# A change to a kernel

A Trainium2 kernel in raw Bass. Each change is traced through the code before it is run; then its result is given, and at the end why.

## The inputs

From the reference program:

~~~python
D_MODEL = 1024
BATCH = 1
SEQ = 512
DEPTH = 1
HEAD_DIM = 64
NSA_HEADS = 8
NSA_KV_HEADS = 2
NSA_GROUP = NSA_HEADS // NSA_KV_HEADS
CMP_LEN = 32
CMP_STRIDE = 16
CMP_HID = 128
SLC_LEN = 64
SLC_TOPN = 16
WINDOW = 512
DSA_HEADS = 8
DSA_KV_RANK = 128
IDX_HEADS = 8
IDX_DIM = 64
DSA_TOPK_MAX = 256
N_EXPERTS = 32
MOE_TOPK = 4
D_EXPERT = 1024
SWIGLU_LIMIT = 7.0
SWIGLU_ALPHA = 1.702
REL_BUCKETS = 32
REL_MAX_DIST = 128
N_BIAS_HEADS = NSA_HEADS + DSA_HEADS
Q_BLOCK = 128
MOE_ROW_BLOCK = 128
NORM_EPS = 1e-6
NEG = -1e30
kernel_name = 'hybrid_nsa_dsa_moe_block'
_drawn_inputs = setup_inputs
def setup_inputs(seed: int = 0) -> dict:
    key = jax.random.key(seed)
    ks = jax.random.split(key, 32)
    L, D, dk = DEPTH, D_MODEL, HEAD_DIM
    d_in = sum(_in_widths())
    f32 = jnp.float32
    def nrm(k, shape, scale):
        return jax.random.normal(k, shape, f32) * scale
    def gain(k, n):
        return 1.0 + 0.02 * jax.random.normal(k, (L, n), f32)
    return {
        'x': jax.random.normal(ks[0], (BATCH, SEQ, D), f32),
        'attn_norm': gain(ks[1], D),
        'w_in': nrm(ks[2], (L, D, d_in), D ** -0.5),
        'nsa_q_norm': gain(ks[3], dk),
        'nsa_k_norm': gain(ks[4], dk),
        'cmp_k_pe': nrm(ks[5], (L, CMP_LEN, dk), 0.1),
        'cmp_k_w1': nrm(ks[6], (L, CMP_LEN * dk, CMP_HID), (CMP_LEN * dk) ** -0.5),
        'cmp_k_b1': nrm(ks[7], (L, CMP_HID), 0.01),
        'cmp_k_w2': nrm(ks[8], (L, CMP_HID, dk), CMP_HID ** -0.5),
        'cmp_v_pe': nrm(ks[9], (L, CMP_LEN, dk), 0.1),
        'cmp_v_w1': nrm(ks[10], (L, CMP_LEN * dk, CMP_HID), (CMP_LEN * dk) ** -0.5),
        'cmp_v_b1': nrm(ks[11], (L, CMP_HID), 0.01),
        'cmp_v_w2': nrm(ks[12], (L, CMP_HID, dk), CMP_HID ** -0.5),
        'dsa_kv_norm': gain(ks[13], DSA_KV_RANK),
        'dsa_w_uk': nrm(ks[14], (L, DSA_KV_RANK, dk), DSA_KV_RANK ** -0.5),
        'dsa_w_uv': nrm(ks[15], (L, DSA_KV_RANK, dk), DSA_KV_RANK ** -0.5),
        'dsa_q_norm': gain(ks[16], dk),
        'dsa_k_norm': gain(ks[17], dk),
        'w_branch_a': nrm(ks[18], (L, NSA_HEADS * dk, D), (NSA_HEADS * dk) ** -0.5),
        'w_branch_b': nrm(ks[19], (L, DSA_HEADS * dk, D), (DSA_HEADS * dk) ** -0.5),
        'w_out': nrm(ks[20], (L, D, D), D ** -0.5),
        'rel_bias': nrm(ks[21], (REL_BUCKETS, N_BIAS_HEADS), 0.2),
        'ffn_norm': gain(ks[22], D),
        'w_router': nrm(ks[23], (L, D, N_EXPERTS), D ** -0.5),
        'b_router': nrm(ks[24], (L, N_EXPERTS), 0.01),
        'w_gate_up': nrm(ks[25], (L, N_EXPERTS, D, 2 * D_EXPERT), D ** -0.5),
        'b_gate_up': nrm(ks[26], (L, N_EXPERTS, 2 * D_EXPERT), 0.01),
        'w_down': nrm(ks[27], (L, N_EXPERTS, D_EXPERT, D), D_EXPERT ** -0.5),
        'b_down': nrm(ks[28], (L, N_EXPERTS, D), 0.01),
    }
def setup_inputs(seed=0):
    import zlib
    import numpy as np
    out = dict(_drawn_inputs(seed))
    spreads = {}
    factors = {'nsa_q_norm': 4.773,
     'nsa_k_norm': 4.259,
     'cmp_k_pe': 3.171,
     'cmp_k_b1': 8.0,
     'cmp_v_b1': 24.83,
     'dsa_kv_norm': 3.247,
     'dsa_q_norm': 3.641,
     'dsa_k_norm': 6.757,
     'b_gate_up': 8.0,
     'b_down': 21.638,
     'cmp_v_pe': 2.919,
     'b_router': 2.78}
    for name, (base, spread) in spreads.items():
        noise = np.random.default_rng([zlib.crc32(name.encode()), seed]).standard_normal(out[name].shape)
        drawn = base * np.exp(spread * noise) if base else spread * noise
        out[name] = __import__('jax').numpy.asarray(drawn.astype(out[name].dtype))
    for name, factor in factors.items():
        out[name] = (out[name] * factor).astype(out[name].dtype)
    return out
~~~

## The kernel

This version passes the check below. Parts that the changes do not touch are left out, as marked.

~~~python
import math
import numpy as np
import concourse.bass as bass
from concourse import mybir
F32 = mybir.dt.float32
F32R = mybir.dt.float32r
I32 = mybir.dt.int32
U32 = mybir.dt.uint32
ALU = mybir.AluOpType
ACT = mybir.ActivationFunctionType
AX = mybir.AxisListType
P = 128
S = 512
NT = S // P
D = 1024
DC = D // P
HD = 64
NH = 8
N_CMP = (S - 32) // 16 + 1
# ... lines 20 to 23 left out
EPS = 1e-6
NE = 32
TOPK = 4
BLOCK_ROWS = 128
SLOTS = S // BLOCK_ROWS
N_PAIRS = S * TOPK
PAD_PAIR = 4096
KB = 1024
def bias_one_hot():
    m = np.arange(5 * P)
    rel = (S - 1) - m
    n = np.maximum(rel, 0)
# ... lines 36 to 42 left out
def pre_moe(nc, io, sb, sem, bank, mem):
    ident, flip = mem["ident"], mem["flip"]
# ... lines 45 to 47 left out
    stat = sb("stat", [P, 4, 32], 17.75)
# ... lines 49 to 102 left out
    oT_lo = sb("oT_lo", [P, 8, S], 188, F32R)
    sig = sb("sig", [P, 2, NT, 512], 108)
    merged = sb("merged", [P, NT, D], 124)
    mT_hi = sb("mT_hi", [P, DC, S], 140, F32R)
    mT_lo = sb("mT_lo", [P, DC, S], 156, F32R)
    x2 = mem["x2"]
    x_loaded = [sem(f"x_loaded{t}") for t in range(NT)]
    gain_loaded, tab_loaded, small_loaded = sem("gain_loaded"), sem("tab_loaded"), sem("small_loaded")
    w_loaded = [sem(f"w_loaded{i}") for i in range(3)]
    consts_made = mem["consts_made"]
    tab_masked, vec_stored = sem("tab_masked"), sem("vec_stored")
# ... lines 114 to 119 stand in the diff
    aux_made, aux_out = sem("aux_made"), sem("aux_out")
# ... lines 121 to 130 left out
    x_reloaded, x2_made = sem("x_reloaded"), mem["x2_made"]
# ... lines 132 to 232 left out
    def pool(pl):
# ... lines 234 to 237 left out
        pl.affine_select(out=ident[:], in_=ident[:], compare_op=ALU.is_equal, fill=0.0, base=0,
                         pattern=[[-1, P]], channel_multiplier=1).then_inc(consts_made, 1)
        pl.affine_select(out=flip[:], in_=flip[:], compare_op=ALU.is_equal, fill=0.0, base=1 - P,
                         pattern=[[1, P]], channel_multiplier=1).then_inc(consts_made, 1)
        pl.affine_select(out=row_ok[:], in_=row_ok[:], compare_op=ALU.is_ge, fill=0.0, base=-31,
                         pattern=[[0, 1]], channel_multiplier=1).then_inc(consts_made, 1)
# ... lines 244 to 249 left out
            src = bass.AP(io["vec_dram"].tensor, 4 * q * 5 * P, [[1, P], [5 * P, 4], [1, S]])
# ... lines 251 to 254 left out
        for qi in range(1, NT):
            pl.wait_ge(idx_added, qi * NH)
            part = score[qi][:, qi * P:(qi + 1) * P]
            pl.affine_select(out=part, in_=part, compare_op=ALU.is_ge, fill=MASKED, base=0,
                             pattern=[[-1, P]], channel_multiplier=1).then_inc(causal_cut, 1)
# ... lines 260 to 281 left out
        def transpose(out, a):
            n = a.shape[0]
            return te.matmul(out, a, ident[0:n, 0:n], is_transpose=True, start=True, stop=True)
# ... lines 285 to 511 left out
    def scalar(ac):
        smalls = [
# ... lines 514 to 519 left out
            (k_gain[:, 4, :], io["dsa_k_norm"][0].partition_broadcast(P)),
        ] + [(k_gain[:, j, :], io["nsa_k_norm"][0].partition_broadcast(P)) for j in range(4)]
        assert len(smalls) == SMALL_LOADS
        ac.dma_start(tab[0:N_BUCKETS, :], io["rel_bias"]).then_inc(tab_loaded, 16)
        ac.dma_start(hot[:], io["bias_hot"]).then_inc(tab_loaded, 16)
        for dst, src in smalls:
            ac.dma_start(dst, src).then_inc(small_loaded, 16)
        def aux_copy(name, dst, src, func=ACT.Copy, inc=True, **kw):
            ac.wait_ge(aux_made, AUX.index(name) + 1)
            i = ac.activation(dst, src, func, **kw)
# ... lines 530 to 536 stand in the diff
            ac.wait_ge(w_loaded[u % 3], unit_loaded(u))
            if u >= 2:
                ac.wait_ge(proj_step, unit_used(u - 2))
            ac.activation(w_hi[u % 2][:, :, 0:n], w_raw[u % 3][:, :, 0:n], ACT.Copy).then_inc(w_hi_made, 1)
        for t in range(NT):
            ac.wait_ge(x_loaded[t], 16)
# ... lines 543 to 549 stand in the diff
        for j in range(8):
            t, half = j // 2, j % 2
            ac.wait_ge(hT_made, j + 1)
            ac.activation(hT_hi[:, 4 * half:4 * half + 4, t * P:(t + 1) * P],
                          bank[:, j % 4, :].rearrange("p (c q) -> p c q", c=4), ACT.Copy).then_inc(hT_hi_out, 1)
        split_unit(1)
        def wait_bank(g, t):
            ac.wait_ge(proj_step, bank_made(g, t))
        def square_rows(rows):
            ac.activation(junk[:, 0:rows.shape[1] * rows.shape[2]].rearrange("p (a b) -> p a b", a=rows.shape[1]),
                          rows, ACT.Square).then_inc(squared, 1)
        for g in range(NG):
            if g + 1 < NG:
                split_unit(2 * g + 2)
            for t in range(NT):
                wait_bank(g, t)
                b = bank[:, t, :]
                if g == G_CKV:
                    if t == 0:
                        ac.wait_ge(hT_lo_out, 8)
                    ac.activation(ckv_rows[:, t, :], b[:, 0:P], ACT.Copy).then_inc(act_step, 1)
                    ac.activation(iw[:, t, :], b[:, P:P + NH], ACT.Copy, scale=NH ** -0.5).then_inc(proj_out, 1)
                elif g == G_IQ:
                    ac.activation(iqT[:, t, :], b, ACT.Copy).then_inc(proj_out, 1)
                elif g in (G_BQ, G_AQ):
                    rows = bq_rows if g == G_BQ else aq_rows
                    ac.activation(rows[:, t * NH:(t + 1) * NH, :], b.rearrange("p (h d) -> p h d", h=NH), ACT.Copy).then_inc(proj_out, 1)
# ... lines 577 to 603 left out
            elif g == G_AQ:
# ... lines 605 to 608 left out
                root(3, NT * NH)
                ac.wait_ge(aux_made, AUX.index("bqT3") + 1)
                for n in range(N_RELU):
                    w = (n // NH + 2) * P
                    ac.wait_ge(idx_made, n + 1)
                    if n >= 2:
# ... lines 615 to 621 stand in the diff
                    aux_copy(f"aqT{c}", aqT[:, c, :], aux(f"aqT{c}"))
        ac.wait_ge(act_step, 4 + 4 + 8)
        ac.wait_ge(proj_out, 24)
        ac.activation(k_square[:], k_rows[:].rearrange("p t j d -> p (t j) d"), ACT.Square).then_inc(squared, 1)
        root(4, NT * 5)
        for kv in range(2):
            ac.wait_ge(aux_made, AUX.index("hid") + 1)
            i = ac.activation(hidT[:, kv].rearrange("p g j -> p (g j)"), aux("hid")[:, 62 * kv:62 * kv + 62],
                              ACT.Gelu_apprx_tanh, bias=b1[:, kv:kv + 1])
# ... lines 631 to 637 stand in the diff
        v = aux("kcvc")[0:N_CMP, 0:2 * P].rearrange("p (a d) -> p a d", a=4)
# ... lines 639 to 641 left out
        ac.activation(junk[0:N_CMP, 0:P].rearrange("p (a b) -> p a b", a=2), kc_rows[:], ACT.Square).then_inc(squared, 1)
        root(5, 2, N_CMP)
# ... lines 644 to 646 left out
        def move_pT(n):
# ... lines 648 to 657 left out
            ac.activation(dst, src, ACT.Copy).then_inc(pT_out, 1)
# ... lines 659 to 678 left out
        for m_, (kind, ab, c, us) in enumerate(MERGE):
# ... lines 680 to 693 left out
            if m_ == 7:
                for j in range(8):
                    t, half = j // 2, j % 2
                    ac.wait_ge(mT_made, j + 1)
                    ac.activation(mT_hi[:, 4 * half:4 * half + 4, t * P:(t + 1) * P],
                                  bank[:, j, :].rearrange("p (c q) -> p c q", c=4), ACT.Copy).then_inc(mT_hi_out, 1)
# ... lines 700 to 706 left out
    def vector(ve):
        count = [0]
        def step(instruction):
            count[0] += 1
            instruction.then_inc(dve_step, 1)
            ve.wait_ge(dve_step, count[0])
# ... lines 713 to 719 stand in the diff
            sq = junk[:, 0:a * b].rearrange("p (a b) -> p a b", a=a) if sq is None else sq
            ve.wait_ge(squared, NT - 1 + n + 1)
            step(ve.reduce_sum(stat[0:parts, 0, 0:a], sq, axis=AX.X))
            mean(n, a, b, parts)
            inverse(n, a, parts)
            step(ve.tensor_tensor(rows, rows, stat[0:parts, 3, 0:a].unsqueeze(2).to_broadcast([parts, a, b]), ALU.mult))
            ve.tensor_tensor(rows, rows, gain, ALU.mult).then_inc(normed, 1)
        def split_unit(u):
            n = unit_width(u)
# ... lines 729 to 740 stand in the diff
        ve.tensor_scalar(aq_gain[:], aq_gain[:], HD ** -0.5, None, ALU.mult).then_inc(gains_scaled, 1)
        split_unit(0)
        for j in range(8):
# ... lines 744 to 746 left out
            ve.tensor_tensor(hT_lo[v], bank[:, j % 4, :].rearrange("p (c q) -> p c q", c=4), hT_hi[v].bitcast(F32),
                             ALU.subtract).then_inc(hT_lo_out, 1)
# ... lines 749 to 800 left out
        def make_logit(n):
# ... lines 802 to 814 left out
            else:
                add = logit[n % 5][:, 0:w] if n in masks else bias_of(it)
# ... lines 817 to 819 left out
        def scale_p(n):
# ... lines 821 to 834 left out
            else:
                v = logit[n % 5][:, 0:keys(it)]
                g = 3 * it["head"] + {"sel": 1, "win": 2}.get(it["kind"], 0)
                gate = gates[:, it["qi"], g:g + 1]
# ... lines 839 to 845 left out
        for n in range(N_ITEMS + 5):
# ... lines 847 to 854 left out
            if n >= 4:
                for g, gr in enumerate(groups):
                    if gr["last"] == n - 4:
                        ve.wait_ge(o_hi_out, g + 1)
                        dst, src = o_view(oT_lo, g)
                        ve.tensor_tensor(dst, src, o_view(oT_hi, g)[0].bitcast(F32), ALU.subtract).then_inc(o_lo_out, 1)
            if n == EARLY_SPLIT:
                split_unit(P1_UNITS)
        for m_, (kind, ab, c, us) in enumerate(MERGE):
# ... lines 864 to 869 left out
            for t in range(NT):
                src = bank[:, 4 * (m_ % 2) + t, :]
                if kind == BRANCH:
                    ve.wait_ge(gate_out, 4 * (2 * c + ab) + t + 1)
                    ve.wait_ge(proj_step, bank_made(NG + m_, t))
                    if ab == 0:
                        ve.tensor_tensor(merged[:, t, cols], src, sig[:, 0, t, :], ALU.mult).then_inc(branch_out, 1)
                    else:
                        step(ve.tensor_tensor(sig[:, 1, t, :], src, sig[:, 1, t, :], ALU.mult))
                        ve.tensor_tensor(merged[:, t, cols], merged[:, t, cols], sig[:, 1, t, :], ALU.add).then_inc(branch_out, 1)
                elif kind == OUT:
# ... lines 881 to 886 stand in the diff
                    ve.wait_ge(mT_hi_out, j + 1)
                    v = (slice(None), slice(4 * half, 4 * half + 4), slice(t * P, (t + 1) * P))
                    ve.tensor_tensor(mT_lo[v], bank[:, j, :].rearrange("p (c q) -> p c q", c=4), mT_hi[v].bitcast(F32),
# ... lines 890 to 897 stand in the diff
def moe(nc, io, out, sb, sem, bank, mem):
    ident, x2 = mem["ident"], mem["x2"]
# ... lines 900 to 915 stand in the diff
    fstat = sb("fstat", [P, 4, NT], 133.25)
    onehot = sb("onehot", [P, NT, TOPK, NE], 200)
    picked = sb("picked", [P, NT, TOPK, NE], 202)
    logits = sb("logits", [P, NT, NE], 204)
    chosen = sb("chosen", [P, NT, NE], 204.5)
    place = sb("place", [P, NT, NE], 205)
    top_val = sb("top_val", [P, NT, 8], 205.5)
    top_idx = sb("top_idx", [P, NT, 8], 205.75, U32)
# ... lines 924 to 939 stand in the diff
    lo = [sb(f"lo{i}", [P, 2048], 100 + 8 * i, F32R) for i in range(SPLIT)]
    xg = [sb(f"xg{i}", [P, D], 132 + 4 * i) for i in range(2)]
# ... lines 942 to 945 left out
    sg = sb("sg", [P, D], 164)
    lin = sb("lin", [P, D], 168)
    ybuf = [sb(f"ybuf{i}", [P, D], 4 + 4 * i) for i in range(2)]
    glu = sb("glu", [P, D], 12)
    act_rows = sb("act_rows", [P, D], 200)
    pick = [sb(f"pick{i}", [2 * NE, P], 204 + 0.5 * i, F32R) for i in range(2)]
    tok_col = [sb(f"tok_col{i}", [P, 1], 205 + i / 32, I32) for i in range(2)]
    dest_col = [sb(f"dest_col{i}", [P, 1], 205.125 + i / 32, I32) for i in range(2)]
# ... lines 954 to 956 left out
    gain_in, router_in, bias_in = sem("ffn_gain_in"), sem("router_in"), sem("bias_in")
    moe_consts, consts_f = sem("moe_consts"), sem("moe_consts_f")
# ... lines 959 to 965 stand in the diff
    unit_hi, unit_lo, unit_done = sem("unit_hi"), sem("unit_lo"), sem("unit_done")
    early_cols, late_cols = sem("early_cols"), sem("late_cols")
    xg_cleared = sem("xg_cleared")
# ... lines 969 to 974 left out
    busiest_made = sem("busiest_made")
    MORE = SLOTS - 1
# ... lines 977 to 984 left out
    proj_step, after_branches = mem["proj_step"], mem["after_branches"]
# ... lines 986 to 992 stand in the diff
        return 12 * s - 4 if not isinstance(s, int) or s > 0 else 0
# ... lines 994 to 1001 left out
    def more_blocks(eng, body, begin=None):
        eng.wait_ge(busiest_made, 1)
# ... lines 1004 to 1012 left out
    def load_unit(sp, s, m, e_gu, e_dn, m_dn=None):
# ... lines 1014 to 1018 left out
        if m_dn is None and m < GU:
            sp.dma_start(raw[k][:], gate_up[bass.ds(e_gu, 1), :, m, :].rearrange("a p n -> (a p) n")).then_inc(unit_in[k], 16)
        else:
            j = m - GU if m_dn is None else m_dn
            sp.dma_start(raw[k][:].rearrange("p (c n) -> p c n", c=2),
                         down[bass.ds(e_dn, 1), :, 2 * j:2 * j + 2, :].rearrange("a p c n -> (a p) c n")).then_inc(unit_in[k], 16)
    def sync(sp):
        sp.wait_ge(proj_step, after_branches)
        sp.dma_start(b_raw[0:NE, 0:2 * D], io["b_gate_up"][0]).then_inc(bias_in, 16)
        sp.dma_start(b_raw[NE:2 * NE, 0:2 * D], io["b_gate_up"][0]).then_inc(bias_in, 16)
        sp.dma_start(b_raw[0:NE, 2 * D:3 * D], io["b_down"][0]).then_inc(bias_in, 16)
        sp.dma_start(b_raw[NE:2 * NE, 2 * D:3 * D], io["b_down"][0]).then_inc(bias_in, 16)
        for m in range(4):
            load_unit(sp, 0, m, 0, 0)
        sp.wait_ge(mem["mT_lo_out"], 8)
        sp.dma_start(ffn_gain[:], io["ffn_norm"][0].partition_broadcast(P)).then_inc(gain_in, 16)
        sp.dma_start(w_router[:], io["w_router"][0].rearrange("(c p) e -> p c e", p=P)).then_inc(router_in, 16)
        sp.dma_start(b_router[:], io["b_router"][0].partition_broadcast(P)).then_inc(router_in, 16)
        sp.wait_ge(mem["w_lo_made"], mem["n_units"])
        for m in range(4, 6):
            load_unit(sp, 0, m, 0, 0)
# ... lines 1040 to 1047 stand in the diff
        with sp.Fori(0, NE // 2 - 1) as pair:
            i = 2 * pair + 1
# ... lines 1050 to 1056 left out
        def more_loads(e, column, n):
            for m in range(GU + DN):
                sp.wait_ge(more_lo, 12 * n + m + 1)
                if m < GU:
                    sp.dma_start(raw[m % RING][:], gate_up[bass.ds(e, 1), :, m, :].rearrange("a p n -> (a p) n"))\
                        .then_inc(more_in[m % RING], 16)
                else:
                    j = m - GU
                    sp.dma_start(raw[m % RING][:].rearrange("p (c n) -> p c n", c=2),
                                 down[bass.ds(e, 1), :, 2 * j:2 * j + 2, :].rearrange("a p c n -> (a p) c n"))\
                        .then_inc(more_in[m % RING], 16)
        more_blocks(sp, more_loads)
    def pool(pl):
        pl.wait_ge(proj_step, after_branches)
# ... lines 1071 to 1077 stand in the diff
        pl.affine_select(out=hot64[:], in_=hot64[:], compare_op=ALU.not_equal, fill=1.0, base=0,
                         pattern=[[-1, NE]], channel_multiplier=1).then_inc(moe_consts, 1)
        pl.wait_ge(moe_consts, 6)
# ... lines 1081 to 1095 stand in the diff
            pl.wait_ge(semaphore, value)
        def token_col(e, p):
            pl.tensor_copy(tok_col[p][:], tokT[:, bass.ds(SLOTS * e, 1)]).then_inc(early_cols, 1)
            pl.wait_ge(early_cols, e + 1)
        def early(e, p):
            pl.indirect_dma_start(xg[p][:], None, io["h2_dram"], bass.IndirectOffsetOnAxis(tok_col[p][:], 0),
                                  bounds_check=S - 1, oob_is_err=False).then_inc(gathered[p], 16)
        def late(e, p):
            pl.tensor_copy(dest_col[p][:], tokT[:, bass.ds(SLOTS * e, 1)]).then_inc(late_cols, 1)
            pl.tensor_copy(gate_col[p][:], gateT[:, bass.ds(SLOTS * e, 1)]).then_inc(late_cols, 1)
            pl.tensor_copy(pick[p][:], hot64[:, bass.ds(e, 1)].to_broadcast([2 * NE, P])).then_inc(late_cols, 1)
        def store(e, p):
            wait_step(y_out, e + 1)
            pl.indirect_dma_start(out_rows, bass.IndirectOffsetOnAxis(dest_col[p][:], 0), ybuf[p][:], None,
# ... lines 1110 to 1116 stand in the diff
        pl.wait_ge(tableT_out, 2)
        pl.wait_ge(h2_stored, 16 * NT)
# ... lines 1119 to 1150 left out
        def more_rows(e, column, n):
# ... lines 1152 to 1154 left out
            pl.tensor_copy(dest_col[0][:], tokT[:, bass.ds(column, 1)]).then_inc(more_cols, 1)
            pl.tensor_copy(pick[0][:], hot64[:, bass.ds(e, 1)].to_broadcast([2 * NE, P])).then_inc(more_cols, 1)
            pl.indirect_dma_start(xg[0][:], None, io["h2_dram"], bass.IndirectOffsetOnAxis(tok_col[0][:], 0),
                                  bounds_check=S - 1, oob_is_err=False).then_inc(more_gathered, 16)
            wait_step(more_y_out, 4 * n + 1)
            pl.indirect_dma_start(out_rows, bass.IndirectOffsetOnAxis(dest_col[0][:], 0), ybuf[0][:], None,
                                  bounds_check=S - 1, oob_is_err=False, compute_op=ALU.add).then_inc(more_stored, 16)
            wait_step(more_stored, 16 * n + 16)
        more_blocks(pl, more_rows)
    def tensor(te):
# ... lines 1165 to 1168 left out
        def transpose(out, a):
            return te.matmul(out, a, ident[:], is_transpose=True, start=True, stop=True)
        for j in range(8):
            t, half = j // 2, j % 2
            te.wait_ge(h2_made, t + 1)
            if j >= 4:
                te.wait_ge(h2T_out, j - 3)
            for c in range(4):
                m = transpose(bank[:, j % 4, c * P:(c + 1) * P], h2[:, t, (4 * half + c) * P:(4 * half + c + 1) * P])
# ... lines 1178 to 1180 left out
        for t in range(NT):
            for k in range(DC):
# ... lines 1183 to 1189 stand in the diff
                m = te.matmul(bank[:, 5, t * NE:(t + 1) * NE], (ones if u < t else tri)[:], chosen[:, u, :],
                              start=u == 0, stop=u == t)
# ... lines 1192 to 1200 stand in the diff
                if not (s_is_first and b < 2 and isinstance(dst_event, int) and dst_event == 0):
# ... lines 1202 to 1272 left out
        def more_products(e, column, n):
# ... lines 1274 to 1296 left out
            for q in range(2):
                i = te.matmul(bank[:, 4 + q, :], pick[0][:], b_parts[:, 2 * D + q * 512:2 * D + q * 512 + 512],
                              start=False, stop=True)
            i.then_inc(more_y, 1)
        more_blocks(te, more_products, begin=lambda: te.sem_inc(more_done, RING))
    def scalar(ac):
        for t in range(NT):
            ac.wait_ge(mem["x2_made"], NT + t + 1)
            if t:
                ac.wait_ge(f_squared, t)
# ... lines 1307 to 1314 stand in the diff
            ac.activation(h2T[:, 4 * half:4 * half + 4, t * P:(t + 1) * P],
                          bank[:, j % 4, :].rearrange("p (c q) -> p c q", c=4), ACT.Copy).then_inc(h2T_out, 1)
        ac.wait_ge(bias_in, 64)
# ... lines 1318 to 1323 stand in the diff
            if not (isinstance(s, int) and s == 0 and m < SPLIT):
                ac.wait_ge(unit_done, first_unit(s) + m - SPLIT + 1)
            ac.activation(hi[k][:], raw[slot(s, m, RAW)][:], ACT.Copy).then_inc(unit_hi, 1)
        def rows_hi(event, dst):
            for b in range(2):
                ac.wait_ge(rowsT_made, event + b + 1)
                ac.activation(dst[:, 4 * b:4 * b + 4, :], bank[:, 6 + b, :].rearrange("p (c q) -> p c q", c=4), ACT.Copy)\
# ... lines 1331 to 1334 left out
        def y_rows(e, p, wait=True):
# ... lines 1336 to 1338 left out
            ac.activation(ybuf[p][:], yb, ACT.Copy, scale=gate_col[p][:]).then_inc(y_out, 1)
        ac.wait_ge(mem["w_lo_made"], mem["n_units"])
        ac.wait_ge(proj_step, after_out)
        ac.wait_ge(tableT_out, 2)
# ... lines 1343 to 1373 left out
        def more_acts(e, column, n):
# ... lines 1375 to 1379 left out
            def splits(first, last):
                for m in range(first, last):
                    ac.wait_ge(more_in[m % RING], 16 * (3 * n + m // RING + 1))
                    ac.wait_ge(more_done, 12 * n + m + 1)
                    ac.activation(hi[m % RING][:], raw[m % RING][:], ACT.Copy).then_inc(more_hi, 1)
# ... lines 1385 to 1389 left out
            splits(GU, GU + DN)
# ... lines 1391 to 1413 stand in the diff
                              b_router[:].unsqueeze(1).to_broadcast([P, NT, NE]), ALU.add))
        for t in range(NT):
            step(ve.max(top_val[:, t, :], logits[:, t, :]))
            step(ve.max_index(top_idx[:, t, :], top_val[:, t, :], logits[:, t, :]))
        step(ve.tensor_copy(top_f[:], top_idx[:, :, 0:TOPK]))
# ... lines 1419 to 1445 stand in the diff
            ve.tensor_tensor(lo[k][:], raw[slot(s, m, RAW)][:], hi[k][:].bitcast(F32), ALU.subtract).then_inc(unit_lo, 1)
        def rows_lo(event, dst, dst_hi):
            for b in range(2):
                ve.wait_ge(rowsT_hi, event + b + 1)
                ve.tensor_tensor(dst[:, 4 * b:4 * b + 4, :], bank[:, 6 + b, :].rearrange("p (c q) -> p c q", c=4),
                                 dst_hi[:, 4 * b:4 * b + 4, :].bitcast(F32), ALU.subtract).then_inc(rowsT_lo, 1)
        def swiglu(s, between=None):
# ... lines 1453 to 1460 left out
            ve.scalar_tensor_tensor(lin[:], lin[:], 1.0, glu[:], ALU.add, ALU.mult).then_inc(lin_made, 1)
            ve.wait_ge(lin_made, 2 * s + 2)
            ve.wait_ge(sg_made, s + 1)
            ve.tensor_tensor(act_rows[:], lin[:], sg[:], ALU.mult).then_inc(act_made, 1)
        for m in range(4):
            split(0, m)
        rows_lo(0, xT_lo[0], xT_hi[0])
        rows_lo(2, xT_lo[1], xT_hi[1])
# ... lines 1469 to 1488 left out
        def more_vectors(e, column, n):
            def rows(first, dst, dst_hi):
                for b in range(2):
                    ve.wait_ge(more_rows_hi, 4 * n + (0 if first else 2) + b + 1)
                    ve.tensor_tensor(dst[:, 4 * b:4 * b + 4, :], bank[:, 6 + b, :].rearrange("p (c q) -> p c q", c=4),
                                     dst_hi[:, 4 * b:4 * b + 4, :].bitcast(F32), ALU.subtract).then_inc(more_rows_lo, 1)
# ... lines 1495 to 1513 left out
        more_blocks(ve, more_vectors, begin=lambda: ve.sem_inc(more_lo, RING))
    return dict(sync=sync, pool=pool, tensor=tensor, scalar=scalar, vector=vector)
def program(nc, io, out):
    base = (nc.sbuf_base + 31) // 32 * 32
    def sb(name, shape, at_kb, dtype=F32):
        return nc.alloc_sbuf_tensor_at(name, shape, dtype, offset=base + int(at_kb * KB))
    bank = nc.alloc_psum_tensor("bank", [P, 8, 512], F32)
    mem = dict(ident=sb("ident", [P, P], 16), flip=sb("flip", [P, P], 16.5), x2=sb("x2", [P, NT, D], 172))
    for n in ("consts_made", "x2_made", "dve_step", "act_step"):
        mem[n] = nc.alloc_semaphore(n)
# ... lines 1524 to 1549 left out
def kernel(**inputs):
# ... lines 1551 to 1554 left out
    arrays["pe_cols"] = np.ascontiguousarray(np.stack(
        [np.asarray(inputs[n]).reshape(16, P).T for n in ("cmp_k_pe", "cmp_v_pe")], axis=1))
    arrays["b1_cols"] = np.ascontiguousarray(np.stack(
# ... lines 1558 to 1564 stand in the diff
    return run_bass_kernel_spmd(nc, [arrays], core_ids=[0]).results[0]["out"]
~~~

## The check

Each version is built for the chip and then run in the instruction-level simulator with its race detector on. The run must end, and the outputs must be finite and agree with the reference within bounds. A version can fail by a data race, a semaphore race, a deadlock, NaN or inf, wrong values, a read of memory that it has not written, or a refusal by the build. The simulator fills memory that was never written with NaN and refuses most reads of bytes that still belong to an earlier tile. The race detector takes semaphore waits and drains, with what follows from them, as order. Queue order serves between TensorE's matmuls and transposes, except in the row-tile case below; on another engine it does not order a compute instruction's write after an earlier compute instruction's read, whatever the distance. It also counts as data races, when nothing orders them, two engines on one PSUM bank and 32-partition quadrant, reads included; two matmuls from different row tiles of one tiling mode into one bank and quadrant; and two Pool instructions in which different Q7 cores both read or both write the same 16 partitions, the cores being counted from each operand's start partition. A wait on an engine's compute instruction covers its earlier compute instructions. Most reads of SBUF or PSUM bytes last written under another tensor's name are refused, padding included.

## Change 1, to the kernel above

~~~diff
--- before.py
+++ after.py
@@ -114,6 +114,7 @@
     hankel_loaded = [sem(f"hankel_loaded{i}") for i in range(2)]
     ik_copied, w1_loaded, c_copied = sem("ik_copied"), sem("w1_loaded"), sem("c_copied")
     squared, mean_made, root_made, normed = sem("squared"), sem("mean_made"), sem("root_made"), sem("normed")
+    h_mean, h_root = sem("h_mean"), sem("h_root")
     hT_made, hT_lo_out, hT_hi_out = sem("hT_made"), sem("hT_lo_out"), sem("hT_hi_out")
     w_hi_made, w_lo_made = sem("w_hi_made"), sem("w_lo_made")
     proj_step, proj_out = sem("proj_step"), sem("proj_out")
@@ -530,7 +531,7 @@
             if inc:
                 i.then_inc(aux_out, 1)
         def root(n, cols, rows=P):
-            ac.wait_ge(mean_made, n + 1)
+            ac.wait_ge(mean_made, n)
             ac.activation(stat[0:rows, 2, 0:cols], stat[0:rows, 1, 0:cols], ACT.Sqrt).then_inc(root_made, 1)
         def split_unit(u):
             n = unit_width(u)
@@ -543,7 +544,8 @@
             if t >= 1:
                 ac.wait_ge(squared, t)
             ac.activation(square[:], x_in[:, t, :], ACT.Square, accum_out=stat[:, 0, t:t + 1]).then_inc(squared, 1)
-        root(0, NT)
+            ac.wait_ge(h_mean, t + 1)
+            ac.activation(stat[:, 2, t:t + 1], stat[:, 1, t:t + 1], ACT.Sqrt).then_inc(h_root, 1)
         aux_copy("vec0", vec[:, 0:512], aux("vec0")[0:2 * NH, 0:512])
         aux_copy("vec1", vec[:, 512:5 * P], aux("vec1")[0:2 * NH, 0:P])
         split_unit(0)
@@ -615,7 +617,7 @@
                         ac.wait_ge(idx_added, n - 1)
                     ac.activation(idx_act[n % 2][:, 0:w], bank[:, 4 + n % 2, 0:w], ACT.Relu, scale=HD ** -0.5).then_inc(idx_relu, 1)
             elif g == G_CS:
-                ac.wait_ge(mean_made, 4)
+                ac.wait_ge(mean_made, 3)
                 aux_copy("ck", craw[0][:], aux("ck"))
                 aux_copy("cv", craw[1][:], aux("cv"))
                 for c in range(4):
@@ -631,7 +633,7 @@
         i.then_inc(aux_out, 1)
         def copy_kT(j):
             if j == 0:
-                ac.wait_ge(mean_made, 5)
+                ac.wait_ge(mean_made, 4)
             aux_copy(f"kT{j}", kT[:, j, :], aux(f"kT{j}"))
         copy_kT(0)
         copy_kT(1)
@@ -713,7 +715,7 @@
         def mean(n, cols, width, rows=P):
             ve.tensor_scalar(stat[0:rows, 1, 0:cols], stat[0:rows, 0, 0:cols], 1.0 / width, EPS, ALU.mult, ALU.add)                .then_inc(mean_made, 1)
         def inverse(n, cols, rows=P):
-            ve.wait_ge(root_made, n + 1)
+            ve.wait_ge(root_made, n)
             step(ve.reciprocal(stat[0:rows, 3, 0:cols], stat[0:rows, 2, 0:cols]))
         def norm_rows(n, rows, gain, sq=None, parts=P):
             _, a, b = rows.shape
@@ -729,12 +731,14 @@
             ve.wait_ge(w_hi_made, u + 1)
             ve.tensor_tensor(w_lo[u % 2][:, :, 0:n], w_raw[u % 3][:, :, 0:n], w_hi[u % 2][:, :, 0:n].bitcast(F32),
                              ALU.subtract).then_inc(w_lo_made, 1)
+        mem["step"] = step
         ve.memset(tab[N_BUCKETS:N_BUCKETS + 1, :], MASKED).then_inc(tab_masked, 1)
-        ve.wait_ge(squared, NT)
-        mean(0, NT, D)
-        inverse(0, NT)
-        ve.wait_ge(gain_loaded, 16)
         for t in range(NT):
+            ve.wait_ge(squared, t + 1)
+            ve.tensor_scalar(stat[:, 1, t:t + 1], stat[:, 0, t:t + 1], 1.0 / D, EPS, ALU.mult, ALU.add).then_inc(h_mean, 1)
+            ve.wait_ge(h_root, t + 1)
+            step(ve.reciprocal(stat[:, 3, t:t + 1], stat[:, 2, t:t + 1]))
+            ve.wait_ge(gain_loaded, 16)
             ve.scalar_tensor_tensor(h_rows[:, t, :], x_in[:, t, :], stat[:, 3, t:t + 1], attn_gain[:], ALU.mult, ALU.mult)                .then_inc(normed, 1)
         ve.wait_ge(small_loaded, 16 * SMALL_LOADS)
         ve.tensor_scalar(bq_gain[:], bq_gain[:], HD ** -0.5, None, ALU.mult).then_inc(gains_scaled, 1)
@@ -881,6 +885,8 @@
                     ve.wait_ge(x_reloaded, 16)
                     ve.wait_ge(proj_step, bank_made(NG + m_, t))
                     ve.tensor_tensor(x2[:, t, cols], src, x2[:, t, cols], ALU.add).then_inc(x2_made, 1)
+                    if c == 1 and t > 0:
+                        mem["norm_x2"](ve, t - 1)
             if m_ == 7:
                 for j in range(8):
                     t, half = j // 2, j % 2
@@ -890,8 +896,6 @@
                                      ALU.subtract).then_inc(mT_lo_out, 1)
             for u in following[1:]:
                 split_unit(u)
-        mem["dve_count"] = count
-        mem["step"] = step
     mem.update(proj_step=proj_step, mT_lo_out=mT_lo_out, w_lo_made=w_lo_made, n_units=N_UNITS,
                after_branches=steps_before[NG + 8], after_out=steps_before[NG + 10])
     return dict(sync=sync, pool=pool, tensor=tensor, scalar=scalar, vector=vector)
@@ -900,16 +904,14 @@
     dve_step = mem["dve_step"]
     tri = sb("tri", [P, P], 0)
     ones = sb("ones", [P, P], 0.5)
-    pairT = sb("pairT", [P, P], 1, I32)
     tokT = sb("tokT", [P, P], 1.5, I32)
     gateT = sb("gateT", [P, P], 2)
     hot64 = sb("hot64", [2 * NE, NE], 2.5)
-    table_sb = sb("table_sb", [P, P, 2], 2.75)
     b_raw = sb("b_raw", [2 * NE, 3 * D], 4)
     b_parts = sb("b_parts", [2 * NE, 3 * D], 188, F32R)
     ffn_gain = sb("ffn_gain", [P, D], 124)
     square = sb("ffn_square", [P, D], 128)
-    h2 = sb("h2", [P, NT, D], 140)
+    h2 = sb("h2", [P, NT, D], 108)
     h2T = sb("h2T", [P, DC, S], 156)
     w_router = sb("w_router_sb", [P, DC, NE], 132)
     b_router = sb("b_router_sb", [P, NE], 133)
@@ -924,16 +926,18 @@
     top_f = sb("top_f", [P, NT, TOPK], 206)
     gate = sb("gate", [P, NT, TOPK], 206.125)
     gate_sum = sb("gate_sum", [P, NT], 206.25)
-    dest_f = sb("dest_f", [P, NT * TOPK], 206.375)
-    dest = sb("dest", [P, NT * TOPK], 206.5, I32)
-    payload = sb("payload", [P, NT, TOPK, 2], 206.625)
-    iota_e = sb("iota_e", [P, NE], 206.875)
-    iota_i = sb("iota_i", [P, NE], 207, I32)
-    iota_slot = sb("iota_slot", [P, NE], 207.25)
+    row_of = sb("row_of", [P, NT * TOPK], 206.375)
+    token_i = sb("token_i", [P, NT, TOPK], 206.5, I32)
+    token_f = sb("token_f", [P, NT, TOPK], 206.625)
+    gate_lo = sb("gate_lo", [P, NT, TOPK], 206.75)
+    gate_hi = sb("gate_hi", [P, NT, TOPK], 206.875, F32R)
+    iota_row_i = sb("iota_row_i", [P, S], 136, I32)
+    iota_row = sb("iota_row", [P, S], 100)
+    row_hot = sb("row_hot", [P, NT * TOPK, S], 68, F32R)
+    entries = sb("entries", [P, NT * TOPK, 3, NE], 102, F32R)
+    table = sb("table", [3 * NE, S], 138)
     busiest_f = sb("busiest_f", [P, 1], 3.75)
     busiest = sb("busiest", [P, 1], 3.78125, I32)
-    pad = sb("pad", [P, 2 * P], 136)
-    pair_i = sb("pair_i", [P, NT, TOPK], 137, I32)
     RAW, SPLIT = 6, 4
     raw = [sb(f"raw{i}", [P, 2048], 20 + 8 * i) for i in range(RAW)]
     hi = [sb(f"hi{i}", [P, 2048], 68 + 8 * i, F32R) for i in range(SPLIT)]
@@ -959,7 +963,8 @@
     f_squared, f_mean, f_root, h2_made, h2_stored = sem("f_squared"), sem("f_mean"), sem("f_root"), sem("h2_made"), sem("h2_stored")
     h2T_made, h2T_out, logits_made = sem("h2T_made"), sem("h2T_out"), sem("logits_made")
     gate_diff, gate_exp, chosen_made, place_made = sem("gate_diff"), sem("gate_exp"), sem("chosen_made"), sem("place_made")
-    padded, dest_made, tabled, table_in = sem("padded"), sem("dest_made"), sem("tabled"), sem("table_in")
+    entries_made, row_hot_made = sem("entries_made"), sem("row_hot_made")
+    table_made, table_out = sem("table_made"), sem("table_out")
     tableT_made, tableT_out = sem("tableT_made"), sem("tableT_out")
     b_hi_made, b_parts_made = sem("b_hi_made"), sem("b_parts_made")
     unit_in = [sem(f"unit_in{i}") for i in range(RAW)]
@@ -986,7 +991,6 @@
     after_out = mem["after_out"]
     gate_up = io["w_gate_up"][0].rearrange("e (c p) n -> e p c n", p=P)
     down = io["w_down"][0].rearrange("e (c p) n -> e p c n", p=P)
-    table = io["table"]
     out_rows = out[0]
     GU, DN = DC, DC // 2
     def first_unit(s):
@@ -1040,8 +1044,6 @@
         for t in range(NT):
             sp.wait_ge(h2_made, t + 1)
             sp.dma_start(io["h2_dram"][t * P:(t + 1) * P, :], h2[:, t, :]).then_inc(h2_stored, 16)
-        sp.wait_ge(tabled, 16 * NT * TOPK)
-        sp.dma_start(table_sb[:].rearrange("p r c -> p (r c)"), table.rearrange("(b r) c -> b (r c)", r=P)).then_inc(table_in, 16)
         for m in range(6, 8):
             load_unit(sp, 0, m, 0, 0)
         sp.dma_start(out_rows.rearrange("(t p) d -> p t d", p=P), x2[:]).then_inc(x2_stored, 16)
@@ -1071,7 +1073,7 @@
         pl.memset(tri[:], 1.0).then_inc(moe_consts, 1)
         pl.memset(ones[:], 1.0).then_inc(moe_consts, 1)
         pl.memset(hot64[:], 0.0).then_inc(moe_consts, 1)
-        pl.iota(iota_i[:], pattern=[[1, NE]], base=0, channel_multiplier=0).then_inc(moe_consts, 1)
+        pl.iota(token_i[:], pattern=[[P, NT], [0, TOPK]], base=-S, channel_multiplier=1).then_inc(moe_consts, 1)
         pl.wait_ge(moe_consts, 4)
         pl.affine_select(out=tri[:], in_=tri[:], compare_op=ALU.is_gt, fill=0.0, base=0,
                          pattern=[[1, P]], channel_multiplier=-1).then_inc(moe_consts, 1)
@@ -1081,15 +1083,7 @@
         pl.affine_select(out=hot64[:], in_=hot64[:], compare_op=ALU.not_equal, fill=1.0, base=-NE,
                          pattern=[[-1, NE]], channel_multiplier=1).then_inc(moe_consts, 1)
         pl.wait_ge(mem["mT_lo_out"], 8)
-        pl.memset(pad[:], float(PAD_PAIR)).then_inc(moe_consts, 1)
-        pl.iota(pair_i[:], pattern=[[P, NT], [S, TOPK]], base=0, channel_multiplier=1).then_inc(moe_consts, 1)
-        pl.wait_ge(moe_consts, 9)
-        pl.dma_start(table.rearrange("(b r) c -> b (r c)", r=P), pad[:]).then_inc(padded, 16)
-        pl.wait_ge(padded, 16)
-        pl.wait_ge(dest_made, 1)
-        for j in range(NT * TOPK):
-            pl.indirect_dma_start(table, bass.IndirectOffsetOnAxis(dest[:, j:j + 1], 0),
-                                  payload[:, j // TOPK, j % TOPK, :], None).then_inc(tabled, 16)
+        pl.iota(iota_row_i[:], pattern=[[1, S]], base=0, channel_multiplier=0).then_inc(moe_consts, 1)
         def wait_step(semaphore, value, met=(b_parts_made, 1)):
             value = value if isinstance(value, int) else pl.snap(value)
             pl.wait_ge(*met)
@@ -1110,7 +1104,7 @@
                                   bounds_check=S - 1, oob_is_err=False, compute_op=ALU.add).then_inc(y_stored[p], 16)
         def stored_before(e, p):
             wait_step(y_stored[p], 8 * (e - p))
-        pl.wait_ge(dest_made, 1)
+        pl.wait_ge(table_out, 1)
         pl.memset(xg[0][:], 0.0).then_inc(xg_cleared, 1)
         pl.memset(xg[1][:], 0.0).then_inc(xg_cleared, 1)
         pl.wait_ge(xg_cleared, 2)
@@ -1183,7 +1177,7 @@
                 m = te.matmul(bank[:, 4, t * NE:(t + 1) * NE], h2T[:, k, t * P:(t + 1) * P], w_router[:, k, :],
                               start=k == 0, stop=k == DC - 1)
         m.then_inc(logits_made, 1)
-        te.wait_ge(moe_consts, 9)
+        te.wait_ge(moe_consts, 7)
         te.wait_ge(chosen_made, 1)
         for t in range(NT):
             for u in range(t + 1):
@@ -1192,9 +1186,16 @@
         for u in range(NT):
             m = te.matmul(bank[:, 5, NT * NE:(NT + 1) * NE], ones[:], chosen[:, u, :], start=u == 0, stop=u == NT - 1)
         m.then_inc(place_made, 1)
-        te.wait_ge(table_in, 16)
-        for c in range(2):
-            m = transpose(bank[:, 4, c * P:(c + 1) * P], table_sb[:, :, c])
+        te.wait_ge(entries_made, 3)
+        for j in range(NT * TOPK):
+            te.wait_ge(row_hot_made, j + 1)
+            m = te.matmul(bank[0:3 * NE, 6, :], entries[:, j].rearrange("p c e -> p (c e)"), row_hot[:, j, :],
+                          start=j == 0, stop=j == NT * TOPK - 1)
+        m.then_inc(table_made, 1)
+        te.wait_ge(table_out, 1)
+        for b in range(SLOTS):
+            m = te.matmul(bank[:, 4, b * 3 * NE:(b + 1) * 3 * NE], table[:, b * P:(b + 1) * P], ident[0:3 * NE, 0:3 * NE],
+                          is_transpose=True, start=True, stop=True)
         m.then_inc(tableT_made, 1)
         def rows_out(dst_event, src, s_is_first):
             for b in range(2):
@@ -1307,8 +1308,8 @@
             else:
                 ac.wait_ge(mem["mT_lo_out"], 8)
             ac.activation(square[:], x2[:, t, :], ACT.Square, accum_out=fstat[:, 0, t:t + 1]).then_inc(f_squared, 1)
-        ac.wait_ge(f_mean, 1)
-        ac.activation(fstat[:, 2, :], fstat[:, 1, :], ACT.Sqrt).then_inc(f_root, 1)
+            ac.wait_ge(f_mean, t + 1)
+            ac.activation(fstat[:, 2, t:t + 1], fstat[:, 1, t:t + 1], ACT.Sqrt).then_inc(f_root, 1)
         for j in range(8):
             t, half = j // 2, j % 2
             ac.wait_ge(h2T_made, j + 1)
@@ -1318,6 +1319,8 @@
         ac.activation(b_parts[:], b_raw[:], ACT.Copy).then_inc(b_hi_made, 1)
         ac.wait_ge(gate_diff, 1)
         ac.activation(gate[:], gate[:], ACT.Exp).then_inc(gate_exp, 1)
+        ac.wait_ge(table_made, 1)
+        ac.activation(table[:], bank[0:3 * NE, 6, :], ACT.Copy).then_inc(table_out, 1)
         def split(s, m):
             k = slot(s, m, SPLIT)
             ac.wait_ge(unit_in[slot(s, m, RAW)], unit_loaded(s, m))
@@ -1391,23 +1394,26 @@
             ac.wait_ge(more_y, n + 1)
             ac.activation(ybuf[0][:], yb, ACT.Copy, scale=gate_col[0][:]).then_inc(more_y_out, 4)
         more_blocks(ac, more_acts)
+    def norm_x2(ve, t):
+        step = mem["step"]
+        ve.wait_ge(f_squared, t + 1)
+        ve.tensor_scalar(fstat[:, 1, t:t + 1], fstat[:, 0, t:t + 1], 1.0 / D, EPS, ALU.mult, ALU.add).then_inc(f_mean, 1)
+        ve.wait_ge(f_root, t + 1)
+        step(ve.reciprocal(fstat[:, 3, t:t + 1], fstat[:, 2, t:t + 1]))
+        ve.wait_ge(gain_in, 16)
+        ve.scalar_tensor_tensor(h2[:, t, :], x2[:, t, :], fstat[:, 3, t:t + 1], ffn_gain[:], ALU.mult, ALU.mult)\
+            .then_inc(h2_made, 1)
+    mem["norm_x2"] = norm_x2
     def vector(ve):
         step = mem["step"]
-        ve.wait_ge(f_squared, NT)
-        ve.tensor_scalar(fstat[:, 1, :], fstat[:, 0, :], 1.0 / D, EPS, ALU.mult, ALU.add).then_inc(f_mean, 1)
-        ve.wait_ge(f_root, 1)
-        step(ve.reciprocal(fstat[:, 3, :], fstat[:, 2, :]))
-        ve.wait_ge(gain_in, 16)
-        for t in range(NT):
-            ve.scalar_tensor_tensor(h2[:, t, :], x2[:, t, :], fstat[:, 3, t:t + 1], ffn_gain[:], ALU.mult, ALU.mult)\
-                .then_inc(h2_made, 1)
+        norm_x2(ve, NT - 1)
         ve.wait_ge(b_hi_made, 1)
         ve.tensor_tensor(b_parts[NE:2 * NE, :], b_raw[NE:2 * NE, :], b_parts[NE:2 * NE, :].bitcast(F32), ALU.subtract)\
             .then_inc(b_parts_made, 1)
-        ve.wait_ge(moe_consts, 9)
-        step(ve.tensor_copy(iota_e[:], iota_i[:]))
-        step(ve.tensor_scalar(iota_slot[:], iota_e[:], float(S), None, ALU.mult))
-        ve.tensor_copy(payload[:, :, :, 0], pair_i[:])
+        ve.wait_ge(moe_consts, 8)
+        ve.wait_ge(proj_step, after_out)
+        step(ve.tensor_copy(iota_row[:], iota_row_i[:]))
+        step(ve.tensor_copy(token_f[:], token_i[:]))
         ve.wait_ge(router_in, 32)
         ve.wait_ge(logits_made, 1)
         step(ve.tensor_tensor(logits[:], bank[:, 4, 0:NT * NE].rearrange("p (t e) -> p t e", t=NT),
@@ -1419,27 +1425,35 @@
         ve.tensor_tensor(gate[:], top_val[:, :, 0:TOPK], top_val[:, :, 0:1].to_broadcast([P, NT, TOPK]), ALU.subtract)\
             .then_inc(gate_diff, 1)
         step(ve.tensor_tensor(onehot[:].rearrange("p t k e -> p (t k) e"),
-                              iota_e[:].unsqueeze(1).to_broadcast([P, NT * TOPK, NE]),
+                              iota_row[:, 0:NE].unsqueeze(1).to_broadcast([P, NT * TOPK, NE]),
                               top_f[:].rearrange("p t k -> p (t k)").unsqueeze(2).to_broadcast([P, NT * TOPK, NE]), ALU.is_equal))
         ve.reduce_sum(chosen[:], onehot[:].rearrange("p t k e -> p t e k"), axis=AX.X).then_inc(chosen_made, 1)
         ve.wait_ge(gate_exp, 1)
         step(ve.reduce_sum(gate_sum[:], gate[:], axis=AX.X))
         step(ve.reciprocal(gate_sum[:], gate_sum[:]))
-        step(ve.tensor_tensor(payload[:, :, :, 1], gate[:], gate_sum[:].unsqueeze(2).to_broadcast([P, NT, TOPK]), ALU.mult))
+        step(ve.tensor_tensor(gate[:], gate[:], gate_sum[:].unsqueeze(2).to_broadcast([P, NT, TOPK]), ALU.mult))
+        step(ve.tensor_copy(gate_hi[:], gate[:]))
+        step(ve.tensor_tensor(gate_lo[:], gate[:], gate_hi[:].bitcast(F32), ALU.subtract))
+        for part, value in enumerate((token_f[:], gate_hi[:].bitcast(F32), gate_lo[:])):
+            ve.tensor_tensor(entries[:, :, part, :], onehot[:].rearrange("p t k e -> p (t k) e"),
+                             value.rearrange("p t k -> p (t k)").unsqueeze(2).to_broadcast([P, NT * TOPK, NE]), ALU.mult)\
+                .then_inc(entries_made, 1)
         ve.wait_ge(place_made, 1)
-        step(ve.tensor_tensor(place[:], bank[:, 5, 0:NT * NE].rearrange("p (t e) -> p t e", t=NT),
-                              iota_slot[:].unsqueeze(1).to_broadcast([P, NT, NE]), ALU.add))
-        step(ve.reduce_max(busiest_f[:], bank[:, 5, NT * NE:(NT + 1) * NE], axis=AX.X))
-        ve.tensor_copy(busiest[:], busiest_f[:]).then_inc(busiest_made, 1)
+        step(ve.tensor_copy(place[:], bank[:, 5, 0:NT * NE].rearrange("p (t e) -> p t e", t=NT)))
         for t in range(NT):
             last = ve.tensor_tensor(picked[:, t], onehot[:, t], place[:, t, :].unsqueeze(1).to_broadcast([P, TOPK, NE]), ALU.mult)
         step(last)
-        step(ve.reduce_sum(dest_f[:], picked[:].rearrange("p t k e -> p (t k) e"), axis=AX.X))
-        ve.tensor_copy(dest[:], dest_f[:]).then_inc(dest_made, 1)
+        step(ve.reduce_sum(row_of[:], picked[:].rearrange("p t k e -> p (t k) e"), axis=AX.X))
+        for j in range(NT * TOPK):
+            ve.tensor_scalar(row_hot[:, j, :], iota_row[:], row_of[:, j:j + 1], None, ALU.is_equal).then_inc(row_hot_made, 1)
+        step(ve.reduce_max(busiest_f[:], bank[:, 5, NT * NE:(NT + 1) * NE], axis=AX.X))
+        ve.tensor_copy(busiest[:], busiest_f[:]).then_inc(busiest_made, 1)
         ve.wait_ge(tableT_made, 1)
-        step(ve.tensor_copy(pairT[:], bank[:, 4, 0:P]))
-        ve.tensor_copy(gateT[:], bank[:, 4, P:2 * P]).then_inc(tableT_out, 1)
-        ve.tensor_single_scalar(tokT[:], pairT[:], PAD_PAIR + S - 1, ALU.bitwise_and).then_inc(tableT_out, 1)
+        tableT = bank[:, 4, 0:SLOTS * 3 * NE].rearrange("p (b c e) -> p c e b", b=SLOTS, c=3)
+        ve.tensor_scalar(tokT[:].rearrange("p (e b) -> p e b", b=SLOTS), tableT[:, 0], float(S), None, ALU.add).then_inc(tableT_out, 1)
+        step(ve.tensor_copy(gateT[:].rearrange("p (e b) -> p e b", b=SLOTS), tableT[:, 1]))
+        ve.tensor_tensor(gateT[:].rearrange("p (e b) -> p e b", b=SLOTS), gateT[:].rearrange("p (e b) -> p e b", b=SLOTS),
+                         tableT[:, 2], ALU.add).then_inc(tableT_out, 1)
         def split(s, m):
             k = slot(s, m, SPLIT)
             ve.wait_ge(unit_hi, first_unit(s) + m + 1)
@@ -1558,7 +1572,7 @@
         [np.asarray(inputs[n]).reshape(P) for n in ("cmp_k_b1", "cmp_v_b1")], axis=1))
     arrays["bias_hot"] = bias_one_hot()
     io = {n: nc.dram_tensor(n, a.shape, mybir.dt.from_np(a.dtype), kind="ExternalInput").ap() for n, a in arrays.items()}
-    for n, shape in (("vec_dram", (2 * NH, 5 * P)), ("h2_dram", (S, D)), ("table", (NE * S, 2))):
+    for n, shape in (("vec_dram", (2 * NH, 5 * P)), ("h2_dram", (S, D))):
         io[n] = nc.dram_tensor(n, shape, F32, kind="Internal").ap()
     out = nc.dram_tensor("out", (1, S, D), F32, kind="ExternalOutput").ap()
     program(nc, io, out)
~~~

### Trace

1. Hunks in order.
   - New `h_mean`, `h_root`. `root`/`inverse` wait for n instead of n+1, and the waits 4→3 and 5→4 on `mean_made` shift too.
   - The first norm runs per row tile.
   - `mem["step"]` is set earlier, and `norm_x2` is called inside the OUT merge.
   - The moe layout drops `pairT`, `table_sb`, `payload`, `pad`, `pair_i`, `dest*`. `h2` moves to 108; new are `iota_row_i` 136, `table` 138, `iota_row` 100, `entries` 102, `row_hot` 68, and small tiles at 206.375 to 207.
   - New `entries_made`, `row_hot_made`, `table_made`, `table_out`; the DRAM table and its DMAs are removed.
   - Pool: `token_i` iota, `iota_row_i` iota, and the `xg` clear now waits on `table_out`.
   - TensorE: 16 matmuls to bank 6, then four transposes to bank 4.
   - ScalarE: per-tile root, then the copy of bank 6 to `table`.
   - VectorE: new entries, one-hot rows and unpacking.

2. Renumbering. The old `mean(0)` and `root(0)` made the first increments of `mean_made` and `root_made`. Both are gone, so norm n=1 gives `mean_made` 1 and `root(1)` waits for 1; n=5 waits for 5. The ordinary norms match. G_CS waited for 4 (norms 0 to 3) and now waits for 3 (norms 1 to 3). `copy_kT` waits for 4 (norms 1 to 4). `squared` still counts NT in the first norm, so `NT - 1 + n + 1` stays right.

3. First norm per tile. t=0: ScalarE squares and gives `squared` 1; VectorE writes stat[:,1,0] and gives `h_mean` 1; ScalarE takes the root and gives `h_root` 1; VectorE computes the reciprocal in `step` and then h_rows. t=3 uses 4 of each. The ScalarE square of t=1 waits for `squared` 1, already met. No cycle: each side needs only its partner's previous event.

4. `norm_x2` in the merge. The OUT pass with c=0 gives `x2_made` 4; c=1 with t gives 5+t. At t=1 VectorE increments to 6 and calls `norm_x2(ve, 0)`, waiting for `f_squared` 1. ScalarE waits for `NT + 0 + 1` = 5, met. Last call: t=3 runs `norm_x2(2)`, needing `f_squared` 3 and `x2_made` 7, while 8 is reached. `moe.vector` then runs index 3. `gain_in` is loaded after `mT_lo_out` 8, which precedes OUT. Nothing here waits on something later on its own queue.

5. `h2` at 108 to 124 lies over `sig` (2·4·512·4 = 16 KiB). Could a sigmoid tile still be in use? `f_squared` 1 follows ScalarE's wait on `mT_lo_out` 8, a VectorE event after the branch reads of `sig`. The write of `h2` is therefore behind them.

6. What later overwrites `h2`? `lo[1]` is 108 to 116 and `lo[2]` is 116 to 124. VectorE writes `lo[1]` in `split(0, 1)` after `unit_hi` 2. The SP DMAs reading `h2` signal `h2_stored`, and the only printed wait on it is Pool's `pl.wait_ge(h2_stored, 16 * NT)`. ScalarE's splits of unit 0 follow `tableT_out` 2, and the chain to `tableT_out` passes TensorE, ScalarE and VectorE but no DMA completion. Issue on SP is not completion. The order of ScalarE's first splits stands in left-out lines 1343 to 1373, so this is a probable second race, not closed by printed lines.

7. New arithmetic. `token_i` is t·128 + p − 512, from −512 to −1; an empty row sums to 0 and `+ float(S)` makes 512, beyond `bounds_check=S - 1`. The values −512 to −1 have few significant bits. The gate is split into hi and lo parts. `entries[:, j]` gives 96 columns, so the output has 96 partitions and 512 columns: one full bank. start is at j=0 and stop at j=15, a single group. Values look right.

8. Transposes: `table[:, b*128:...]` is [96,128], and the output is 128 by 96 at columns 96b, last 288 to 384 of bank 4. The logits read of bank 4 was stepped before `chosen_made`, so it is ordered. The view `(b c e) -> c e b` gives [P, 32, 4], matching the `(e b)` columns read at `SLOTS * e`. VectorE has one PSUM input in each such instruction.

9. PSUM sharing. VectorE reads `busiest` from bank 5 while TensorE writes bank 6, which is a different bank. ScalarE reads bank 6 after `table_made` 1. TensorE then writes bank 4 after `table_out` 1. No collision is seen.

10. `row_hot` at 68 to 100 and `iota_row`/`entries` at 100 to 108 overlay `hi` and `lo[0]`. `ve.wait_ge(proj_step, after_out)` precedes the writes. ScalarE's `hi` writes wait for `tableT_out`, which follows `tableT_made` and so TensorE's reads. This overlay holds.

11. `iota_row_i` at 136 to 138 lies in the old `merged` range, and Pool writes it after `mT_lo_out` 8. `moe_consts` now counts 4 first, two or more selects up to 7, and the new iota as 8. The matmul waits for 7: `tri`, `ones` and `hot64` are complete without the iota. VectorE waits for 8.

12. Overlays of `xg`. `xg[i]` is [P, 1024] fp32, 4 KiB, at 132 + 4i, so `xg[1]` covers 136 to 140. `table` is [96, 512] fp32, 2 KiB, at 138 to 140. The two share partitions 0 to 95 across the whole of `table`. Who guards the clear? The printed Pool lines are:
   `pl.wait_ge(table_out, 1)`, `pl.memset(xg[0][:], 0.0)`, `pl.memset(xg[1][:], 0.0)`.
   `table_out` is incremented by ScalarE's copy that writes `table`. That covers the write, and VectorE's reads of `iota_row_i` and `b_router` too.

13. But the reader of `table` is TensorE: `te.wait_ge(table_out, 1)` and then four transposes with `table[:, b * P:(b + 1) * P]`. Both engines are released by the same value 1. The transposes signal `tableT_made`, from which `tableT_out` follows, but `pl.wait_ge(tableT_out, 2)` stands after both memsets and after `xg_cleared`. Could another wait order them? Between `table_out` and the memset on Pool there is none. The Trainium skill's architecture overview states that the engines have separate instruction streams and synchronize only through semaphores. The memset of `xg[1]` and the reads of `table` are thus unordered on every schedule.

14. Would a stale-owner read come first? The memset of `xg[0]` precedes that of `xg[1]` on Pool, while the transposes are four short matmuls, so they are likely to read intact data. The failure would then be the ordering one, not wrong values or a refused read. In the old code `dest_made` was enough because `table_sb` lay at 2.75, away from `xg`.

15. Weighing. The certain fault is Pool's memset of `xg[1]` against TensorE's read of `table`, both released by `table_out` 1. The `h2` store against `lo[1]` is later and only probable. The norm changes, counts, values and banks hold. The forecast is a data race in SBUF.

Verdict before the run: it fails with a data race (chance of passing: 4 in 100).

### Result

The version failed with a data race.

~~~text
RaceCondition: Single-core race (core 0)
WRITE(xg1_180) without proper synchronization with prior op READ(table_162) which is PE instruction #2273, but this WRITE is only synchronized with PE instructions through #2272.
Prior Instruction I-4084 :  PE Matmult wait:S[table_out]>=1 out=[dt.float32@bank_set+2048:[[4096, 128], [1, 96]]] in=[dt.float32@ident_49_set:[[128, 96], [1, 96]], dt.float32@table_162_set:[[512, 96], [1, 128]]] start_tensor_calc=True stop_tensor_calc=True is_transpose=True tile_size=(128, 128) tile_position=(0, 0) 
Current Instruction I-962 :  PL Memset out=[dt.float32@xg1_180_set:[[1024, 128], [1, 1024]]] mode=Const constant=0  update:S[xg_cleared]++1
~~~

## Trying a fix

Steps 12 and 13 found this fault: WRITE(xg1_180) is the Pool memset of `xg[1]`, and PE #2273 is a transpose reading `table_162`. The clear has to wait for `tableT_made`. Step 6 names the same slip for `h2`: VectorE's `split(0, 1)` has no printed wait on `h2_stored`.

~~~diff
--- before.py
+++ after.py
@@ -1105,5 +1105,5 @@
         def stored_before(e, p):
             wait_step(y_stored[p], 8 * (e - p))
-        pl.wait_ge(table_out, 1)
+        pl.wait_ge(tableT_made, 1)
         pl.memset(xg[0][:], 0.0).then_inc(xg_cleared, 1)
         pl.memset(xg[1][:], 0.0).then_inc(xg_cleared, 1)
@@ -1477,4 +1477,5 @@
             ve.wait_ge(sg_made, s + 1)
             ve.tensor_tensor(act_rows[:], lin[:], sg[:], ALU.mult).then_inc(act_made, 1)
+        ve.wait_ge(h2_stored, 16 * NT)
         for m in range(4):
             split(0, m)
~~~

`tableT_made` rises on the last transpose, so its wait covers all four reads of `table` and, through `table_out`, ScalarE's write. The transposes need nothing from the clear, so no cycle arises. The `h2_stored` wait puts `lo[1]` and `lo[2]` behind the four stores, which need only `h2_made` and earlier work. No count or space changes. The risk left is a later overlay or value fault in left-out lines that the first race hid. Chance of passing: 85 in 100.

The patched version passed the check.

The pass confirms that the `table` pair is closed; the patched version was not run on a chip. The patch's first hunk cures the fault and keeps the overlap of `table` and `xg[1]`, giving up only an earlier clear. No run tested the `h2_stored` hunk alone, so its need is not proven. It also holds `split(0, 0)`, whose `lo[0]` ends at 108; the wait could stand in front of `split(0, 1)`.

## Why change 1 failed

The rule is the check's: only semaphore waits and drains, with what follows from them, order these accesses between engines. The Trainium skill's architecture overview likewise says that engines synchronize only through semaphores. Before the change `table_sb` lay at 2.75, outside `xg`, so waiting for `dest_made` was enough. A chip has the same hazard: zeroed table columns would lose tokens and gates, though the `xg[0]` memset ahead may often let the transposes finish first (not run).

The trace in hindsight. One clause is worded too widely: step 6 says that the chain to `tableT_out` passes no DMA completion, but VectorE waits there for `router_in` 32 and `gain_in` 16. What the chain lacks in its printed lines is a completion of the `h2` stores, so the step's conclusion stands as a probable fault. Step 13 decides the case, using the overlap in step 12, and both hold.

The result settles the `table` pair. It does not show the probable second fault of step 6, the SP store of `h2` against VectorE's write of `lo[1]`. The patched version rules that one out, since `ve.wait_ge(h2_stored, 16 * NT)` stands before `split(0, m)`. Step 6 rested partly on left-out ScalarE lines, as it said. Step 14's claim that the transposes likely read intact data is a guess.

To carry over. When a buffer moves onto bytes that another engine later overwrites, check that the overwrite is ordered after all of the buffer's reads; a semaphore raised by its writer also releases the readers and puts none of their reads before the overwrite.
